# A change to a kernel

A Trainium2 kernel in Tile. Each change is traced through the code before it is run; then its result is given, and at the end why.

## The inputs

From the reference program:

~~~python
D_MODEL = 1024
BATCH = 1
SEQ = 1024
DEPTH = 2
CHUNK = 64
LEFT_CHUNKS = 8
BAND_CHUNKS = LEFT_CHUNKS + 1
N_HEADS = 16
HEAD_DIM = D_MODEL // N_HEADS
REL_CLIP = 128
LRU_WIDTH = ((4 * D_MODEL // 3 + 127) // 128) * 128
N_LRU_BLOCKS = 16
LRU_BLOCK = LRU_WIDTH // N_LRU_BLOCKS
LRU_C = 8.0
CONV_WIDTH = 4
D_FF = 4 * D_MODEL
N_A_LAYERS = DEPTH // 2
N_B_LAYERS = DEPTH - N_A_LAYERS
EPS = 1e-6
kernel_name = "yoco_rglru_chunk_relbias_trunk"
_drawn_inputs = setup_inputs
def setup_inputs(seed: int = 0) -> dict:
    key = jax.random.key(seed)
    ks = jax.random.split(key, 32)
    f32 = jnp.float32
    D, W = D_MODEL, LRU_WIDTH
    def nrm(k, shape, fan_in):
        return jax.random.normal(k, shape, f32) * (fan_in ** -0.5)
    u = jax.random.uniform(ks[10], (N_A_LAYERS, W), f32, 0.9, 0.999)
    a0 = u ** (1.0 / LRU_C)
    lru_lambda = jnp.log(a0) - jnp.log1p(-a0)
    return {
        "x": jax.random.normal(ks[0], (BATCH, SEQ, D), f32),
        "c": jax.random.normal(ks[1], (BATCH, D), f32),
        "ada_w": nrm(ks[2], (DEPTH, D, 6 * D), D),
        "ada_b": 0.02 * jax.random.normal(ks[3], (DEPTH, 6 * D), f32),
        "norm1_g": 1.0 + 0.05 * jax.random.normal(ks[4], (DEPTH, D), f32),
        "norm2_g": 1.0 + 0.05 * jax.random.normal(ks[5], (DEPTH, D), f32),
        "mlp_w1": nrm(ks[6], (DEPTH, D, D_FF), D),
        "mlp_w2": nrm(ks[7], (DEPTH, D_FF, D), D_FF),
        "lru_w_in": nrm(ks[8], (N_A_LAYERS, D, 2 * W), D),
        "lru_conv_w": nrm(ks[9], (N_A_LAYERS, CONV_WIDTH, W), CONV_WIDTH),
        "lru_conv_b": 0.02 * jax.random.normal(ks[11], (N_A_LAYERS, W), f32),
        "lru_gate_a_w": nrm(ks[12], (N_A_LAYERS, N_LRU_BLOCKS, LRU_BLOCK, LRU_BLOCK), LRU_BLOCK),
        "lru_gate_a_b": 0.02 * jax.random.normal(ks[13], (N_A_LAYERS, W), f32),
        "lru_gate_x_w": nrm(ks[14], (N_A_LAYERS, N_LRU_BLOCKS, LRU_BLOCK, LRU_BLOCK), LRU_BLOCK),
        "lru_gate_x_b": 0.02 * jax.random.normal(ks[15], (N_A_LAYERS, W), f32),
        "lru_lambda": lru_lambda,
        "lru_w_out": nrm(ks[16], (N_A_LAYERS, W, D), W),
        "kv_norm_g": 1.0 + 0.05 * jax.random.normal(ks[17], (D,), f32),
        "kv_ada_w": nrm(ks[18], (D, 2 * D), D),
        "kv_ada_b": 0.02 * jax.random.normal(ks[19], (2 * D,), f32),
        "kv_w": nrm(ks[20], (D, 2 * D), D),
        "k_norm_g": 1.0 + 0.05 * jax.random.normal(ks[21], (HEAD_DIM,), f32),
        "attn_w_q": nrm(ks[22], (N_B_LAYERS, D, D), D),
        "q_norm_g": 1.0 + 0.05 * jax.random.normal(ks[23], (N_B_LAYERS, HEAD_DIM), f32),
        "rel_bias": 0.5 * jax.random.normal(ks[24], (N_B_LAYERS, N_HEADS, 2 * REL_CLIP + 1), f32),
        "attn_w_o": nrm(ks[25], (N_B_LAYERS, D, D), D),
    }
def setup_inputs(seed=0):
    import zlib
    import numpy as np
    out = dict(_drawn_inputs(seed))
    spreads = {}
    factors = {'lru_gate_a_b': 8.0,
     'lru_gate_x_b': 8.0,
     'kv_norm_g': 7.375,
     'kv_ada_b': 8.0,
     'k_norm_g': 8.0,
     'attn_w_q': 2.73,
     'q_norm_g': 8.0,
     'rel_bias': 5.07}
    for name, (base, spread) in spreads.items():
        noise = np.random.default_rng([zlib.crc32(name.encode()), seed]).standard_normal(out[name].shape)
        drawn = base * np.exp(spread * noise) if base else spread * noise
        out[name] = __import__('jax').numpy.asarray(drawn.astype(out[name].dtype))
    for name, factor in factors.items():
        out[name] = (out[name] * factor).astype(out[name].dtype)
    return out
~~~

## The kernel

This version passes the check below. Parts that the changes do not touch are left out, as marked.

~~~python
from contextlib import ExitStack
import concourse.bass as bass
import concourse.tile as tile
from concourse import mybir
from concourse.masks import make_identity
from concourse._compat import with_exitstack
F32 = mybir.dt.float32
F32R = mybir.dt.float32r
AF = mybir.ActivationFunctionType
ALU = mybir.AluOpType
AX = mybir.AxisListType.X
S = 1024
D = 1024
KD = 8
W = 1408
NT = 11
BLK = 88
NH = 16
HD = 64
EPS = 1e-6
HALF = 512
BIG = 1e30
def _done(t):
    return [b for b in range(W // BLK) if (b * BLK + BLK - 1) // 128 == t]
def _pieces(b):
    lo, hi = b * BLK, b * BLK + BLK
    for t in range(lo // 128, (hi - 1) // 128 + 1):
        a, z = max(lo, t * 128), min(hi, t * 128 + 128)
        yield t, slice(a - t * 128, z - t * 128), slice(a - lo, z - lo)
_VEC = {}
# ... lines 31 to 37 left out
NVEC = _off
STEPS = range(16)
PROD = [(0, 0, "B11", 0, True), (0, 1, "T1", 1, True), (1, 0, "T2", 0, False),
        (1, 1, "B22", 1, False), (2, 1, "B21", 2, True), (2, 0, "T3", 0, False),
        (3, 0, "T4", 0, False)]
HID = ["B11", "T2", "T1", "B22", "B21", "T3", "T4", "B12"]
HLOADS = [("B11", "T1"), ("T2", "B22"), ("B21", "T3"), ("T4",)]
NAMES = [x[2] for x in PROD]
class Stream:
    def __init__(self, nc, slot, wh, ws):
        self.nc, self.slot, self.wh, self.ws, self.ns = nc, slot, wh, ws, 7
        self.items = []
        self.loaded = self.raw = self.ring = self.pos = self.now = 0
        self.queue = {"p": [], "w": [], "a": [], "u": []}
        self.live = {"w": 0, "a": 0, "u": 0}
        self.cap = {"w": 8, "a": 0, "u": 3}
        self.lag = {"p": 4, "w": 0, "a": 2, "u": 4}
        self.hold = None
        self.used = -1
        self.stop = ()
        self.timed = self.early = False
        self.stored = set()
        self.los, self.jobs = [], []
    def item(self, loads, parts, to="w", rows=128, raw=True, after=None, use=None,
             dep=None):
        it = dict(loads=loads, parts=parts, to=to, rows=rows, raw=raw, after=after, use=use, dep=dep,
                  n=len(self.items), at=0, op=[], left=1 if use else len(parts), need=[],
                  cost=sum(1 if one else 2 for _, _, one in parts))
        self.items.append(it)
        self.queue[to].append(it)
        return it
    def add(self, src, n, use=None):
        if use is None:
            return self.item([(0, n, src)], [(0, n, False)], rows=src.shape[0])
        prev = self.items[-1] if self.items else None
        return self.item([(0, n, src)], [], to="u", after=prev, use=lambda t: use(t[:, :n]))
    def add_quad(self, a11, a12, a21, a22, n, eng):
        both = (0, 2 * n, False)
        its = [self.item([(0, n, a11)], [both]), self.item([], [both]),
               self.item([(n, n, a12)], [both]),
               self.item([(0, n, a21), (n, n, a22)], [(n, n, True)])]
        def sums():
            x0, x1, x2, x3 = (it["st"] for it in its)
            a, b = slice(0, n), slice(n, 2 * n)
            for out, in0, in1, op in ((x0[:, b], x3[:, a], x3[:, b], ALU.add),
                                      (x2[:, a], x3[:, a], x0[:, a], ALU.subtract),
                                      (x1[:, a], x2[:, a], x3[:, b], ALU.add),
                                      (x1[:, b], x2[:, b], x1[:, a], ALU.subtract)):
                eng.tensor_tensor(out=out, in0=in0, in1=in1, op=op)
        pre = dict(its[3], parts=[], use=lambda t: sums(), left=1, raw=None, need=[its[3]], at=0)
        self.queue["p"].append(pre)
        for it in its:
            it["need"] = [pre]
        return its
    def load(self, most=None):
        while self.loaded < (len(self.items) if self.hold is None else self.hold):
            it = self.items[self.loaded]
            if most is not None and it["n"] >= most:
                return
            if it["dep"] is not None and it["dep"] not in self.stored:
                return
            if it["raw"]:
                if self.raw >= self.ns:
                    return
                self.raw += 1
            else:
                if self.live["u"] >= self.cap["u"]:
                    return
                self.live["u"] += 1
            it["ring"] = it["raw"] and self.ring < 7
            if it["ring"]:
                self.ring += 1
                st = self.ws.tile([128, 1024], F32, name=f"ws{it['n']}", tag="ws")
            else:
                st = self.slot()
            for o, n, src in it["loads"]:
                dst = st[: src.shape[0], o : o + n]
                if len(src.shape) == 3:
                    dst = dst.rearrange("p (a b) -> p a b", b=src.shape[2])
                self.nc.sync.dma_start(dst, src)
            it["st"], it["tick"] = st, self.now
            self.loaded += 1
    def ready(self, it, kind, most):
        if it["n"] >= self.loaded or (most is not None and it["n"] >= most):
            return False
        if any(x["left"] and x["raw"] is None for x in it["need"]):
            return False
        if self.timed:
            t = self.items[it["n"]]["tick"]
            if self.now < t + self.lag[kind]:
                return False
        elif it["after"] is not None and it["after"]["left"]:
            return False
        if it["use"]:
            return not self.timed or kind == "p" or self.used < self.now
        return self.live[it["to"]] + (1 if it["parts"][it["at"]][2] else 2) <= self.cap[it["to"]]
    def step(self, it):
        it["left"] -= 1
        if it["use"]:
            it["use"](it["need"][0]["st"] if it["raw"] is None else it["st"])
            self.used = self.now
            self.at(0 if self.early else 2, self.release, it)
        else:
            c0, n, one = it["parts"][it["at"]]
            rows, src = it["rows"], it["st"][: it["rows"], c0 : c0 + n]
            def tile(what):
                if it["to"] == "a":
                    return self.slot(F32R)
                return self.wh.tile([128, 1024], F32R, name=f"{what}{it['n']}", tag="wh")
            early, hi = self.early, tile("wh")
            hi, lo = (hi[:, 0:n], hi[:, n : 2 * n]) if one else (hi, tile("wl"))
            self.nc.scalar.activation(out=hi[:rows, :n], in_=src, func=AF.Copy)
            it["at"] += 1
            def low():
                self.nc.vector.tensor_tensor(
                    out=lo[:rows, :n], in0=src, in1=hi[:rows, :n].bitcast(F32), op=ALU.subtract)
                it["op"].append((hi, lo))
                it["hi"], it["lo"] = it["op"][0]
                if not early and len(it["op"]) == len(it["parts"]):
                    self.at(2, self.release, it)
            self.live[it["to"]] += 1 if one else 2
            if self.timed:
                self.los.append((self.now - 1, n / HALF, low))
            else:
                low()
            if early and not it["left"]:
                self.release(it)
    def release(self, it):
        if it["raw"]:
            self.raw -= 1
            self.ring -= it["ring"]
        elif it["raw"] is False:
            self.live["u"] -= 1
    def at(self, d, f, *a):
        if self.timed and d:
            self.jobs.append((self.now + d, f, a))
        else:
            f(*a)
    def run(self):
        while True:
            due = [x for x in self.jobs if x[0] <= self.now]
            if not due:
                return
            for x in due:
                self.jobs.remove(x)
                x[1](*x[2])
    def late(self, cost, low):
        if self.timed:
            self.los.append((self.now, cost, low))
        else:
            low()
    def flush(self, most=4):
        keep = []
        for low in self.los:
            if most <= 0 or low[0] == self.now:
                keep.append(low)
                continue
            most -= low[1]
            low[2]()
        self.los = keep
    def tick(self, most=4):
        self.run()
        self.flush(most)
        self.now += 1
        self.pump()
    def drain(self):
        while self.jobs or self.los:
            jobs, self.jobs = self.jobs, []
            for _, f, a in jobs:
                f(*a)
            los, self.los = self.los, []
            for low in los:
                low[2]()
    def pump(self, most=None):
        more = True
        while more:
            more = False
            self.load(most)
            for kind, q in self.queue.items():
                if q and kind not in self.stop and self.ready(q[0], kind, most):
                    more = True
                    self.step(q[0])
                    if not q[0]["left"]:
                        q.pop(0)
    def next(self):
        while self.items[self.pos]["to"] != "w":
            self.pos += 1
        it = self.items[self.pos]
        self.pos += 1
        assert self.timed or "hi" in it, "split not emitted"
        return it
    def free(self, to, n):
        self.live[to] -= n
        self.pump()
    def done(self, it):
        self.free(it["to"], it["cost"])
@with_exitstack
def trunk(ctx: ExitStack, tc: tile.TileContext, I, out, dbg=None, stop=None):
    nc = tc.nc
    V, A_, PE, G = nc.vector, nc.scalar, nc.tensor, nc.gpsimd
    cp = ctx.enter_context(tc.tile_pool(name="cp", bufs=1))
    ap_ = ctx.enter_context(tc.tile_pool(name="ap", bufs=38))
    whp = ctx.enter_context(tc.tile_pool(name="whp", bufs=8))
    wsp = ctx.enter_context(tc.tile_pool(name="wsp", bufs=7))
    pp = tc.tile_pool(name="pp", bufs=8, space=bass.MemoryType.PSUM)
    pools = {"b": pp.__enter__()}
    dp = ctx.enter_context(tc.tile_pool(name="dp", bufs=1, space=bass.MemoryType.DRAM))
    cnt = [0]
    def slot(dt=F32, tag="a", shape=(128, 1024)):
        cnt[0] += 1
        return ap_.tile(list(shape), dt, name=f"s{cnt[0]}", tag=tag)
    def bank(shape=(128, 512)):
        cnt[0] += 1
        return pools["b"].tile(list(shape), F32, name=f"b{cnt[0]}", tag="b")
    def hs(half):
        return slice(half * HALF, (half + 1) * HALF)
    def mm3(ps, ah, al, bh, bl, start, stop, more=False):
        PE.matmul(ps, ah, bh, start=start, stop=False, skip_group_check=more)
        PE.matmul(ps, ah, bl, start=False, stop=False, skip_group_check=more)
        return PE.matmul(ps, al, bh, start=False, stop=stop, skip_group_check=more).ins
    def split(src, hi, lo):
        A_.activation(out=hi, in_=src, func=AF.Copy)
        V.tensor_tensor(out=lo, in0=src, in1=hi.bitcast(F32), op=ALU.subtract)
    vec = cp.tile([128, NVEC], F32, name="vec")
    nc.scalar.dma_start(vec, I["vecs"])
    def vc(n, i=0, w=1):
        o = _VEC[n][0] + i
        return vec[:, o : o + w]
    ident = cp.tile([128, 128], F32, name="ident")
    make_identity(nc, ident)
    ones = cp.tile([128, 128], F32, name="ones")
    G.memset(ones, 1.0)
    cb = cp.tile([128, 1024], F32, name="cb")
    mods = [cp.tile([128, 48], F32, name=f"mod{l}") for l in range(2)]
    kvmod = cp.tile([128, 16], F32, name="kvmod")
    aa = cp.tile([128, 40], F32, name="aa")
    ws = Stream(nc, slot, whp, wsp)
    def ada_use(dst, bias, after=None):
        def use(t):
            V.tensor_tensor_reduce(out=t, in0=t, in1=cb, op0=ALU.mult, op1=ALU.add, scale=1.0,
                                   scalar=bias, accum_out=dst)
            if after is not None:
                after()
        return use
    def gain(i, mod, j, g, m, w):
        V.scalar_tensor_tensor(out=aa[:, i * 8 + m : i * 8 + m + w],
                               in0=mod[:, j * 8 + m : j * 8 + m + w], scalar=1.0, in1=g,
                               op0=ALU.add, op1=ALU.mult)
    def ada_items(src, dst, bias, j, row, gi=None, g=None):
        its = []
        for m in range(8):
            after = None
            if g is not None and m == 7:
                after = lambda: gain(gi, dst, j, vc(g, 0, 8), 0, 8)
            its.append((src[row + m], 1024,
                        ada_use(dst[:, j * 8 + m : j * 8 + m + 1], vc(bias, row + m), after)))
        return its
    ada = I["ada"]
    def part(l, j):
        gi, g = {1: (2 * l, f"n1g{l}"), 4: (2 * l + 1, f"n2g{l}")}.get(j, (None, None))
        return ada_items(ada[l], mods[l], f"ab{l}", j, j * 8, gi, g)
    rest = part(0, 2) + part(0, 4) + part(0, 3) + part(0, 5)
    def some(n):
        for _ in range(n):
            if rest:
                ws.add(*rest.pop(0))
    def gate_item(bs):
        for b in bs:
            if b % 4 == 0:
                ws.add(I["gates"][b // 4], 8 * BLK)
    def w_in(*us):
        for u in us:
            ws.add(I["w_in"][u], 1024)
# ... lines 311 to 321 left out
    ygd = dp.tile([NT, 128, S], F32, name="ygd")
    ygits = []
    def yg_items(n):
        for _ in range(n):
            k = len(ygits)
            ygits.append(ws.item([(0, S, ygd[k])], [(0, HALF, True), (HALF, HALF, True)], to="a",
                                 dep=k))
    def w_out(c, j):
        kn = 4 if c else 3
        ws.add(I["w_out"][c * 4 + j][:, : kn * 256], kn * 256)
# ... lines 332 to 346 left out
    hid = dp.tile([16, 128, 8, HALF], F32, name="hid")
    hitems = {}
    assert len(rest) == 72
    def ada_late(n):
        for _ in range(n):
            if rest:
                src, _n, use = rest.pop(0)
                ws.item([(0, 1024, src)], [], to="u", raw=False, use=use)
    def hid_item(l, what):
        (p, nm), n = what[0], len(what)
        v, p = p, p % 16
        if n == 1:
            src = hid[p][:, HID.index(nm) : HID.index(nm) + 1]
        elif what[1][0] == v:
            i, d = HID.index(nm), HID.index(what[1][1]) - HID.index(nm)
            src = hid[p][:, i : i + d + 1 : d]
        else:
            src = hid[p : p + 2, :, HID.index(nm)].rearrange("a p b -> p a b")
        it = ws.item([(0, n * HALF, src)], [(x * HALF, HALF, True) for x in range(n)], to="a")
        for x, w in enumerate(what):
            hitems[(l, *w)] = (it, x)
    def mlp_units(l):
        for f in range(4):
            ws.add(I["w1"][l][f], 1024)
        for q in range(2, 16):
            u, v = I["w1"][l][2 * q], I["w1"][l][2 * q + 1]
            ws.add_quad(u[:, :512], u[:, 512:], v[:, :512], v[:, 512:], 512, V)
            ada_late(0 if l or q == 2 else 2 if q in (3, 15) else 3)
        for s in STEPS[: 16 if l else 15]:
            def quad(s):
                c = slice(s * 128, s * 128 + 512)
                ws.add_quad(*(I["w2"][l][s % 4][x][:, c] for x in range(4)), 512,
                            G if s > 1 else V)
            if s == 0:
                for nm in NAMES:
                    hid_item(l, [(0, nm), (1, nm)])
                    hid_item(l, [(2, nm), (3, nm)])
                    if nm == "B11":
                        quad(0)
            else:
                quad(s)
            if l or s < 14:
                if s < 15:
                    for nms in HLOADS:
                        hid_item(l, [(s + 4, nm) for nm in nms])
        if l == 0:
            for e in range(2):
                ws.add(I["w2t"][e], 1024)
            hid_item(l, [(18, "B11"), (18, "B12")])
            hid_item(l, [(18, "B22"), (18, "B21")])
            hid_item(l, [(16, "B12"), (17, "B12")])
            hid_item(l, [(15, "B12")])
# ... lines 399 to 407 left out
    ws.hold = len(ws.items)
# ... lines 409 to 411 left out
    class Norm:
        def __init__(self, h, a, sh):
            self.h, self.a, self.sh = h, a, sh
            self.acc = None
            self.r = slot()
            self.hh, self.hl = [None] * KD, [None] * KD
        def sq(self, k, cols, lag=1):
            n = cols.stop - cols.start
            if self.acc is None:
                self.acc = slot()
            if k == 0:
                A_.activation(out=self.acc[:, cols], in_=self.h[k][:, cols], func=AF.Square)
            else:
                t = slot()
                A_.activation(out=t[:, :n], in_=self.h[k][:, cols], func=AF.Square)
                ws.at(lag, lambda: V.tensor_tensor(out=self.acc[:, cols], in0=self.acc[:, cols],
                                                   in1=t[:, :n], op=ALU.add))
        def mm(self, half, ps=None):
            ps = ps or bank()
            for j in range(4):
                o = half * HALF + j * 128
                PE.matmul(ps[:, j : j + 1], self.acc[:, o : o + 128], ones[:, 0:1], start=True,
                          stop=True)
            cnt[0] += 1
            q = cp.tile([128, 16], F32, name=f"q{cnt[0]}", tag="q", bufs=2)
# ... lines 437 to 445 left out
        def bc(self, half, ps=None):
            ps = ps or bank()
            PE.matmul(ps, ones, self.dg[:, :HALF], start=True, stop=True)
            A_.activation(out=self.r[:, hs(half)], in_=ps, func=AF.Copy)
        def mod(self, half, ks):
            modulate(self, ks, half, self.h, self.r, self.a, self.sh)
# ... lines 452 to 465 left out
    class NormS(Norm):
        def __init__(self, h, a, sh):
            super().__init__(h, a, sh)
            self.op = {}
            cnt[0] += 1
            self.dram = dp.tile([KD, 128, S], F32, name=f"hsp{cnt[0]}")
        def sq(self, k, cols, lag=1):
            nc.sync.dma_start(self.dram[k][:, cols], self.h[k][:, cols])
            super().sq(k, cols, lag)
        def mod(self, half, ks):
            ts = [self.h[k][:, hs(half)] for k in ks]
            for k, t in zip(ks, ts):
                V.scalar_tensor_tensor(out=t, in0=t, scalar=self.a[:, k : k + 1],
                                       in1=self.r[:, hs(half)], op0=ALU.mult, op1=ALU.mult)
            def parts():
                for k, t in zip(ks, ts):
                    A_.activation(out=t, in_=t, func=AF.Identity, bias=self.sh[:, k : k + 1])
                    self.part(t, f"B{1 + k // 4}{1 + half}", k % 4)
            ws.at(1, parts)
        def part(self, src, name, k):
            o = slot(F32R)
            hi, lo = o[:, :HALF], o[:, HALF:]
            A_.activation(out=hi, in_=src, func=AF.Copy)
            def low():
                V.tensor_tensor(out=lo, in0=src, in1=hi.bitcast(F32), op=ALU.subtract)
                self.op[name, k] = (hi, lo)
            ws.late(1, low)
        def sums(self, k):
            assert all((f"B{a}{b}", k) in self.op for a in (1, 2) for b in (1, 2))
            x, y = self.h[k], self.h[k + 4]
            a, b = hs(0), hs(1)
            for out, in0, in1 in ((y[:, b], x[:, b], y[:, b]), (x[:, b], x[:, b], x[:, a]),
                                  (x[:, a], x[:, a], y[:, b]), (y[:, a], y[:, a], x[:, a])):
                V.tensor_tensor(out=out, in0=in0, in1=in1, op=ALU.subtract)
            for src, nm in ((x[:, b], "T1"), (x[:, a], "T2"), (y[:, b], "T3"), (y[:, a], "T4")):
                ws.at(1, self.part, src, nm, k)
    def rsqrt(v, s, y, u):
        A_.activation(out=s, in_=v, func=AF.Sqrt)
        V.reciprocal(out=y, in_=s)
        V.tensor_tensor(out=u, in0=y, in1=y, op=ALU.mult)
        V.tensor_tensor(out=u, in0=u, in1=v, op=ALU.mult)
        V.tensor_scalar(out=u, in0=u, scalar1=-0.5, scalar2=1.5, op0=ALU.mult, op1=ALU.add)
        V.tensor_tensor(out=y, in0=y, in1=u, op=ALU.mult)
    def proj(it, half, hh, hl):
        ps = bank()
        for k in range(KD):
            c = slice(k * 128, (k + 1) * 128)
            mm3(ps, it["hi"][:, c], it["lo"][:, c], hh[k][:, hs(half)], hl[k][:, hs(half)],
                k == 0, k == KD - 1)
        return ps
    class Quads:
        def __init__(self):
            self.late = None
        def product(self, x, its, bk, n, mov, read, after):
            w, e, nm, b, new = PROD[x]
            it = its[w]
            for k in range(n):
                c = slice((e * n + k) * 128, (e * n + k) * 128 + 128)
                mh, ml = mov[nm, k]
                mm3(bk[b], it["hi"][:, c], it["lo"][:, c], mh, ml, new and k == 0, k == n - 1,
                    True)
            read(x, bk[b])
            ws.flush()
            after(x)
            if x in (1, 3, 5, 6):
                ws.live["w"] -= it["cost"]
            ws.now += 1
            ws.pump()
        def end(self):
            if self.late is not None:
                late, self.late = self.late, None
                self.product(6, *late)
        def step(self, *a):
            a = (a[0], [bank() for _ in range(3)], *a[1:])
            for x in range(6):
                self.product(x, *a)
                if x == 1:
                    self.end()
            self.late = a
    def tail(its, body, nrm):
        for n, it in enumerate(its):
            for m in body(n, it, 0):
                if nrm:
                    nrm.sq(m, hs(0))
        for n, it in enumerate(its):
            for m in body(n, it, 1):
                if nrm:
                    nrm.sq(m, hs(1))
            ws.done(it)
            if nrm:
                if n == 0:
                    nrm.mm(0)
                elif n == 1:
                    nrm.bc(0)
                    nrm.mod(0, (0, 1))
                elif n < len(its) - 1:
                    nrm.mod(0, (2, 3, 4))
                else:
                    nrm.mod(0, range(5 if n == 3 else 2, KD))
    def head(k, nrm, more=False):
        if more and k < 4:
            nrm.mod(0, (k + 4,))
        if k == 1:
            nrm.mm(1)
        elif k == 2:
            nrm.bc(1)
            ws.at(1, nrm.mod, 1, (0, 1))
            ws.at(2, nrm.mod, 1, (2, 3))
        elif k == 4:
            nrm.mod(1, (4, 5))
            ws.at(1, nrm.mod, 1, (6, 7))
    def dump(name, tiles):
        if dbg and name in dbg:
            for k, t in enumerate(tiles):
                nc.sync.dma_start(dbg[name][k], t if t.dtype == F32 else t.bitcast(F32))
    order = ExitStack()
# ... lines 582 to 584 left out
    def load_x(half):
        for k in range(KD):
            nc.sync.dma_start(xt[k][:, hs(half)], I["xT"][k][:, hs(half)])
    def load_ada(k):
        for j in (1, 0):
            t = slot()
            nc.sync.dma_start(t, ada[0][j * 8 + k])
            st.append(t)
# ... lines 593 to 604 left out
    sp = cp.tile([128, 8 * 16], F32, name="sp")
# ... lines 606 to 627 left out
    def ada_k(k):
        for j in (1, 0):
            ada_use(mods[0][:, j * 8 + k : j * 8 + k + 1], vc("ab0", j * 8 + k))(st.pop(0))
        gain(0, mods[0], 1, vc("n1g0", k), k, 1)
    def sq_b(*ks):
        for k in ks:
            n1.sq(k, hs(1))
    def normed(half, *ks):
        for k in ks:
            V.tensor_tensor(out=xt[k][:, hs(half)], in0=xt[k][:, hs(half)],
                            in1=n1.r[:, hs(half)], op=ALU.mult)
    def moded(k, half):
        if n1.hh[k] is None:
            n1.hh[k], n1.hl[k] = slot(F32R), slot(F32R)
        t, hi = (a[k][:, hs(half)] for a in (xt, n1.hh))
        A_.activation(out=t, in_=t, func=AF.Identity, scale=n1.a[:, k : k + 1],
                      bias=n1.sh[:, k : k + 1])
        A_.activation(out=hi, in_=t, func=AF.Copy)
    def lows(k, half):
        t, hi, lo = (a[k][:, hs(half)] for a in (xt, n1.hh, n1.hl))
        V.tensor_tensor(out=lo, in0=t, in1=hi.bitcast(F32), op=ALU.subtract)
# ... lines 649 to 670 left out
    def products(us, half, k):
        c = slice(k * 128, (k + 1) * 128)
        for u in us:
            if callable(first[u]):
                first[u] = first[u]()
            if pss[u][half] is None:
                pss[u][half] = bank()
            it = first[u]
            mm3(pss[u][half], it["hi"][:, c], it["lo"][:, c], hh[k][:, hs(half)],
                hl[k][:, hs(half)], k == 0, k == KD - 1)
# ... lines 681 to 722 left out
    ws.timed = True
    ws.lag["w"] = 2
    at = ws.at
    def tick():
        ws.tick(2)
    xc, xb, yg, ym, xraw, R = {}, {}, {}, {}, {}, {}
    def gelu(t, pss):
        yg[t] = slot()
        for half, ps in enumerate(pss):
            A_.activation(out=yg[t][:, hs(half)], in_=ps, func=AF.Gelu_apprx_tanh)
    def xr_out(t, half, ps):
        if half == 0:
            xraw[t], xc[t] = slot(), slot()
        A_.activation(out=xc[t][:, hs(half)], in_=ps, func=AF.Identity,
                      scale=vc("cw", 3 * NT + t), bias=vc("cb", t))
        A_.activation(out=xraw[t][:, hs(half)], in_=ps, func=AF.Copy)
    def conv(t):
        xr, y = xraw.pop(t), xc[t]
        for d in (1, 2, 3):
            V.scalar_tensor_tensor(out=y[:, d:], in0=xr[:, : S - d],
                                   scalar=vc("cw", (3 - d) * NT + t), in1=y[:, d:],
                                   op0=ALU.mult, op1=ALU.add)
    def copies(t):
        for b in _done(t):
            x = slot()
            for u, ps, bs in _pieces(b):
                G.dma_start(x[bs], xc[u][ps])
            xb[b] = [x]
    def split_hi(t):
        for b in _done(t):
            hi = slot(F32R)
            A_.activation(out=hi[:BLK], in_=xb[b][0][:BLK], func=AF.Copy)
            xb[b].append(hi)
    def split_lo(t):
        for b in _done(t):
            x, hi = xb[b]
            lo = slot(F32R)
            V.tensor_tensor(out=lo[:BLK], in0=x[:BLK], in1=hi[:BLK].bitcast(F32),
                            op=ALU.subtract)
            xb[b].append(lo)
    def conved(t):
        conv(t)
        at(1, copies, t)
        late = t > 2
        at(4 if late else 3, split_hi, t)
        at(5 if late else 4, split_lo, t)
# ... lines 769 to 772 left out
        it = gunit[0]
# ... lines 774 to 788 left out
    def tanhs(bs):
        for b in bs:
            R[b].append(slot()[:BLK])
            A_.activation(out=R[b][2], in_=R[b][0], func=AF.Tanh, scale=n4[:BLK, b : b + 1])
    def roots(bs):
        for b in bs:
            R[b].append(slot()[:BLK])
            A_.activation(out=R[b][3], in_=R[b][2], func=AF.Sqrt)
        for b in bs:
            r = R[b][0]
            A_.activation(out=r, in_=r, func=AF.Exp, scale=n8[:BLK, b : b + 1])
    def scan(b):
        r, x, tau, v = R.pop(b)
        V.scalar_tensor_tensor(out=v, in0=r, scalar=1.0, in1=v, op0=ALU.add, op1=ALU.mult)
        V.scalar_tensor_tensor(out=r, in0=r, scalar=1.0, in1=tau, op0=ALU.add, op1=ALU.mult)
        V.tensor_scalar(out=r, in0=r, scalar1=-1.0, scalar2=1.0, op0=ALU.mult, op1=ALU.add)
        at(1, scan2, b, r, x, tau, v)
    def scan2(b, r, x, tau, v):
        V.tensor_tensor(out=v, in0=v, in1=x, op=ALU.mult)
        V.tensor_tensor_scan(out=tau, data0=r, data1=v, initial=0.0, op0=ALU.mult, op1=ALU.add)
        at(1, ycopy, b, tau)
    def ycopy(b, tau):
        for u, ps, bs in _pieces(b):
            if u not in ym:
                ym[u] = slot()
            G.dma_start(ym[u][ps], tau[bs])
            if ps.stop == 128:
                at(2, gated, u)
    def gated(u):
        y, g = ym.pop(u), yg.pop(u)
        V.tensor_tensor(out=g, in0=g, in1=y, op=ALU.mult)
        at(1, nc.sync.dma_start, ygd[u], g)
        at(3, ws.stored.add, u)
    def recur(bs):
        for b in bs:
            gates(b)
        tanhs(bs)
        roots(bs)
        for n, b in enumerate(bs):
            at(3 + 2 * n, scan, b)
# ... lines 829 to 841 left out
    def xr(t):
        proj2(ws.next(), lambda half, ps: xr_out(t, half, ps))
        conved(t)
    def gate(t):
        pss = []
        proj2(ws.next(), lambda half, ps: pss.append(ps))
        at(0, gelu, t, pss)
# ... lines 849 to 854 left out
    for it in first[1:]:
# ... lines 856 to 874 left out
    def load_h(n):
        for _ in range(n):
            h.append(slot())
            nc.sync.dma_start(h[-1], I["xT"][len(h) - 1])
# ... lines 879 to 881 left out
    def part_of(ps, it, e, half, ys, first, last):
        n = len(ys)
        for k, y in enumerate(ys):
            s = slice(k * 256 + e * 128, k * 256 + e * 128 + 128)
            gh, gl = y["op"][half]
            mm3(ps, it["hi"][:, s], it["lo"][:, s], gh, gl, first and k == 0, last and k == n - 1)
    def into_h(m, half, ps):
        V.scalar_tensor_tensor(out=h[m][:, hs(half)], in0=ps, scalar=g1[:, m : m + 1],
                               in1=h[m][:, hs(half)], op0=ALU.mult, op1=ALU.add)
    chunks = [(half, e) for half in range(2) for e in range(2)]
    for j in range(4):
# ... lines 893 to 896 left out
        for c, ys in enumerate((ygits[:3], ygits[3:7])):
            for ps, (half, e) in zip(pss, chunks):
                part_of(ps, its[c], e, half, ys, c == 0, c == 1)
                if c:
                    into_h(2 * j + e, half, ps)
                elif j == 0 and half == 0:
                    load_h(2)
                tick()
# ... lines 905 to 908 left out
    ws.cap["a"] = 8
    its = [ws.next() for _ in range(4)]
    def chunk(j, half, e):
        m, ps = 2 * j + e, bank()
        part_of(ps, its[j], e, half, ygits[7:], True, True)
        into_h(m, half, ps)
        at(int(m < KD - 1), n2.sq, m, hs(half), int(m < KD - 2))
# ... lines 916 to 919 left out
    for j in range(4):
        for e in range(2):
            chunk(j, 1, e)
            n = 2 * j + e
            if n == 1:
                n2.mm(0)
            elif n == 3:
                n2.bc(0)
            elif n > 3:
                n2.mod(0, (n - 4,))
            ws.tick()
# ... lines 931 to 935 left out
    if stop == "mixer":
        return
    def mlp(l, h, nrm, nxt, last=None):
        with ExitStack() as given:
            if l:
                given.enter_context(tc.manual_schedule())
            ws.timed = ws.early = True
            h = mlp_body(l, h, nrm, nxt, last)
            ws.drain()
            ws.timed = ws.early = False
        if l == 0:
            order.close()
        return h
    def mlp_body(l, h, nrm, nxt, last):
        g2 = mods[l][:, 40:48]
        def store(p, ca, cb_):
            f = "p (a b) -> p a b"
            def squares():
                nc.scalar.dma_start(hid[p][:, 0:8:7], ca.rearrange(f, a=2))
                nc.scalar.dma_start(hid[p][:, 3:5], cb_.rearrange(f, a=2))
            def sums():
                a, b = hs(0), hs(1)
                for out, in0, in1 in ((cb_[:, a], ca[:, b], cb_[:, a]),
                                      (ca[:, b], ca[:, b], ca[:, a]),
                                      (ca[:, a], ca[:, a], cb_[:, a]),
                                      (cb_[:, b], cb_[:, b], ca[:, a])):
                    V.tensor_tensor(out=out, in0=in0, in1=in1, op=ALU.subtract)
            def rest_():
                nc.scalar.dma_start(hid[p][:, 1:3], ca.rearrange(f, a=2))
                nc.scalar.dma_start(hid[p][:, 5:7], cb_.rearrange(f, a=2))
            for d, job in zip((2, 4, 13) if p == 14 else (6, 8, 13) if p == 15 else (2, 4, 8),
                              (squares, sums, rest_)):
                ws.at(d, job)
        def relu2(t, src=None):
            A_.activation(out=t, in_=t if src is None else src, func=AF.Relu)
            A_.activation(out=t, in_=t, func=AF.Square)
        its = [ws.next() for _ in range(4)]
        ps = [bank() for _ in its]
        hk = [(slot(), slot()) for _ in range(2)]
        place = {(0, 0): (0, 0), (0, 1): (0, 1), (1, 1): (1, 0), (1, 0): (1, 1)}
        def out(f, half, ps):
            x, y = place[f % 2, half]
            t = hk[f // 2][x][:, hs(y)]
            relu2(t, ps)
        def plain(ps, it, k, half):
            c = slice(k * 128, (k + 1) * 128)
            mh, ml = nrm.op[f"B{1 + k // 4}{1 + half}", k % 4]
            mm3(ps, it["hi"][:, c], it["lo"][:, c], mh, ml, k == 0, k == KD - 1)
        ws.ns = 6
        for k in range(KD + 1):
            for f, it in enumerate(its):
                for x in ([k] if k < KD else []) if f < 3 else [6, 7] if k == KD else range(k - 2, k - 1):
                    if x >= 0:
                        plain(ps[f], it, x, 0)
            ws.flush()
            head(k, nrm, l == 0)
            ws.stop = ("p",) if k < 5 else ()
            if k == 7:
                for f in range(3):
                    out(f, 0, ps[f])
            elif k == 8:
                out(3, 0, ps[3])
                nrm.sums(0)
            if k:
                ws.tick()
        for f, it in enumerate(its):
            ps = bank()
            for k in range(KD):
                plain(ps, it, k, 1)
                if k == 3:
                    if f < 3:
                        nrm.sums(f + 1)
                    ws.tick()
            out(f, 1, ps)
            ws.done(it)
            if f % 2:
                store(f // 2, *hk[f // 2])
            ws.tick()
        ws.ns = 7
        h = [None] * KD
        def reload(*ks):
            for k in ks:
                h[k] = slot()
                nc.sync.dma_start(h[k], nrm.dram[k])
        quads = Quads()
        for p in range(2, 16):
            ca, cb_ = slot(), slot()
            spots = (ca[:, hs(0)], cb_[:, hs(0)], ca[:, hs(1)], ca[:, hs(1)], ca[:, hs(0)],
                     cb_[:, hs(0)], cb_[:, hs(1)])
            def read(x, ps, spots=spots):
                t = spots[x]
                if x < 3:
                    A_.activation(out=t, in_=ps, func=AF.Copy)
                elif x < 6:
                    V.tensor_tensor(out=t, in0=t, in1=ps, op=ALU.add)
                    ws.at(1, relu2, t)
                else:
                    relu2(t, ps)
            def after(x, p=p, ca=ca, cb_=cb_):
                ws.run()
                if x == 6:
                    store(p, ca, cb_)
                if (p, x) == (15, 0):
                    ws.lag["p"] = 2
                if p == 15:
                    ws.cap["a"] = 4 * x + 4
                    if x == 3:
                        reload(0, 1)
            quads.step([ws.next() for _ in range(4)], 4, nrm.op, read, after)
        if nxt is not None:
            nxt.h = h
        def add(m, half, ps):
            t = h[m][:, hs(half)]
            V.scalar_tensor_tensor(out=t, in0=ps, scalar=g2[:, m : m + 1], in1=t, op0=ALU.mult,
                                   op1=ALU.add)
        finals = []
        def final():
            while finals:
                m, half = finals.pop(0)
                if last is not None:
                    last(h, (m,), half)
                else:
                    nxt.sq(m, hs(half))
        def operand(p, nm):
            it, x = hitems[l, p, nm]
            return it["op"][x]
        class Operands:
            def __init__(self, s):
                self.s = s
            def __getitem__(self, at):
                return operand(self.s + at[1], at[0])
        for s in STEPS[: 16 if l else 15]:
            m1, m2 = 2 * (s % 4), 2 * (s % 4) + 1
            spots = ((m1, 0), (m2, 1), (m1, 1), (m1, 1), (m1, 0), (m2, 1), (m2, 0))
            def read(x, ps, s=s, spots=spots):
                final()
                add(*spots[x], ps)
                if s > 11 and x > 2:
                    finals.append(spots[x])
            def after(x, s=s):
                ws.run()
                if x == 3 and s < 3:
                    reload(2 + 2 * s, 3 + 2 * s)
                if x == 6 and s in (1, 9):
                    ws.ns = 8 if s == 1 else 7
                if s < 15:
                    ws.live["a"] -= 4 if l == 0 and s == 14 and NAMES[x][0] == "T" else 1
            quads.step([ws.next() for _ in range(4)], 4, Operands(s), read, after)
        quads.end()
        final()
        ws.ns = 7
        if l == 0:
            its = [ws.next() for _ in range(2)]
            kinds = (("B11", "B21"), ("B12", "B22"))
            def plain2(ps, e, half, ks):
                for k in ks:
                    c = slice(k * 128, (k + 1) * 128)
                    mh, ml = operand(15 + k // 2, kinds[half][k % 2])
                    mm3(ps, its[e]["hi"][:, c], its[e]["lo"][:, c], mh, ml, k == 0, k == KD - 1)
            for e in range(2):
                ps = bank()
                plain2(ps, e, 0, range(4))
                final()
# ... lines 1099 to 1102 left out
                ws.tick()
            ps = bank()
            plain2(ps, 0, 1, range(4))
            nxt.mm(0)
# ... lines 1107 to 1112 left out
            nxt.mod(0, (0, 1, 2))
            ps = bank()
            plain2(ps, 1, 1, range(KD))
            ws.done(its[1])
# ... lines 1117 to 1127 left out
    hsp = dp.tile([KD, 128, S], F32, name="hsp")
# ... lines 1129 to 1133 left out
    ssq = cp.tile([128, 2, 8, 16], F32, name="ssq")
    def tokens_out(dst, sq, g, t, ps):
        for p in range(4):
            A_.activation(out=dst[4 * g + p][:, t * 128 : (t + 1) * 128],
                          in_=ps[:, p * 128 : (p + 1) * 128], func=AF.Copy)
        if sq is not None:
            x = slot()
            A_.activation(out=x[:, :HALF], in_=ps, func=AF.Square)
            V.tensor_reduce(out=ssq[:, sq, t, 8 * g : 8 * g + 8],
                            in_=x[:, :HALF].rearrange("p (n d) -> p n d", n=8), axis=AX, op=ALU.add)
# ... lines 1144 to 1159 left out
    def kvmodulate(ks):
        for half in range(2):
            modulate(KV, ks, half, h, n3.r, aa[:, 32:40], kvmod[:, 0:8])
# ... lines 1163 to 1167 left out
    rqk = cp.tile([128, 2, 8, 16], F32, name="rqk")
    gqk, gk = (cp.tile([128, HD], F32, name=n) for n in ("gqk", "gk"))
# ... lines 1170 to 1200 left out
    pp = tc.tile_pool(name="pa", bufs=4, space=bass.MemoryType.PSUM)
    ps2 = tc.tile_pool(name="ps2", bufs=2, space=bass.MemoryType.PSUM)
# ... lines 1203 to 1213 left out
        def view(t):
            return t.rearrange("p (n q) -> p n q", n=4)
# ... lines 1216 to 1221 left out
    LAY = {1: (0, 0), 0: (0, 1), 2: (1, 0), 3: (1, 1), 5: (2, 0), 4: (2, 1)}
    prep = {}
    def prepare(hd, part):
        p, e = hd // 2, hd % 2
        res = prep.setdefault(hd, {})
        if part < 2:
            nm, src = (("k", kt_), ("q", qt))[part]
            dup = wsp.tile([128, 1024], F32 if part == 0 else F32R, name=f"d{nm}{hd}", tag="ws")
# ... lines 1230 to 1240 left out
            hi = whp.tile([128, 1024], F32R, name=f"t{nm}{hd}", tag="wh")
            if nm == "k":
                lo = whp.tile([128, 1024], F32R, name=f"l{nm}{hd}", tag="wh")
# ... lines 1244 to 1258 left out
        v2 = whp.tile([128, 1024], F32R, name=f"v{hd}", tag="wh")
# ... lines 1260 to 1272 left out
    def widths(i):
        return 128 * min(3, max(0, i - 1))
    def scores(hd, j):
        R = prep[hd]
        bn = bns[hd % 2]
        ptile = []
        sm = cp.tile([128, 8], F32, name=f"sm{hd}_{j}", tag="sm", bufs=4)
        for e in range(2):
# ... lines 1281 to 1284 left out
            sc = pools["s"].tile([128, 1024], F32, name=f"sc{cnt[0]}", tag="s")
# ... lines 1286 to 1333 left out
    def values(hd, j, n):
        R = prep[hd]
# ... lines 1336 to 1366 left out
    N = len(todo)
    LAG = 3
# ... lines 1369 to 1386 left out
    pp = ctx.enter_context(tc.tile_pool(name="pz", bufs=8, space=bass.MemoryType.PSUM))
# ... lines 1388 to 1393 left out
    def oproj(m, it, half):
        ps = proj(it, half, oh, ol)
        V.scalar_tensor_tensor(out=h[m][:, hs(half)], in0=ps, scalar=g1b[:, m : m + 1],
                               in1=h[m][:, hs(half)], op0=ALU.mult, op1=ALU.add)
        return [m]
    for m in range(4):
        it = ws.next()
# ... lines 1401 to 1407 left out
    def last(h, ms, half):
        for m in ms:
            nc.sync.dma_start(out[m][:, hs(half)], h[m][:, hs(half)])
    mlp(1, h, n4_, None, last)
def layouts(inputs):
    import numpy as np
    g = {k: np.asarray(v) for k, v in inputs.items()}
    C = np.ascontiguousarray
    L = {}
    L["xT"] = C(g["x"][0].T.reshape(8, 128, 1024))
    def col(v):
        return v.reshape(-1, 128).T
    def blk(v):
        a = np.zeros((128, 16), np.float32)
        a[:BLK] = v.reshape(16, BLK).T
        return a
    v = np.zeros((128, NVEC), np.float32)
    def put(n, a):
        o, w = _VEC[n]
        assert a.shape == (128, w), (n, a.shape)
        v[:, o : o + w] = a
# ... lines 1429 to 1445 left out
    def units(w, k, n):
        kk, nn = w.shape
        return w.reshape(kk // (128 * k), k, 128, nn // n, n).transpose(0, 3, 2, 1, 4).reshape(
            -1, 128, k * n)
# ... lines 1450 to 1461 left out
    def grouped(w):
        u = units(w, 2, 512)
        return u.reshape(4, -1, 128, 1024).transpose(1, 0, 2, 3).reshape(-1, 128, 1024)
# ... lines 1465 to 1471 left out
OUT = (8, 128, 1024)
TCARGS = dict(schedule_with_timeline_sim=True)
def kernel(**inputs):
# ... lines 1475 to 1478 left out
    L = layouts(inputs)
    nc = _bacc.Bacc("TRN2", target_bir_lowering=False, num_devices=1, dynamic_dma_scratch_size=1024)
    arrays, I = {}, {}
    for n, a in L.items():
        arrays[f"in_{n}_dram"] = a
        I[n] = nc.dram_tensor(f"in_{n}_dram", a.shape, mybir.dt.from_np(a.dtype),
                              kind="ExternalInput").ap()
    out = nc.dram_tensor("out_0_dram", OUT, F32, kind="ExternalOutput").ap()
# ... lines 1487 to 1492 left out
~~~

## The check

Each version is built for the chip and then run in the instruction-level simulator with its race detector on. The run must end, and the outputs must be finite and agree with the reference within bounds. A version can fail by a data race, a semaphore race, a deadlock, NaN or inf, wrong values, a read of memory that it has not written, or a refusal by the build. The simulator fills memory that was never written with NaN and refuses most reads of bytes that still belong to an earlier tile. Tile gives a tile its slot at its first write; tiles of one tag take their slots in the order in which the code first writes them, while other ready work may be reordered; a deadlock over slots is found when the kernel is built.

## Change 1, to the kernel above

~~~diff
--- before.py
+++ after.py
@@ -55,7 +55,7 @@
         self.hold = None
         self.used = -1
         self.stop = ()
-        self.timed = self.early = False
+        self.timed = self.early = self.strict = False
         self.stored = set()
         self.los, self.jobs = [], []
     def item(self, loads, parts, to="w", rows=128, raw=True, after=None, use=None,
@@ -89,6 +89,10 @@
         for it in its:
             it["need"] = [pre]
         return its
+    def interleave(self, n):
+        q = self.queue["w"]
+        a, b = q[-n : -n // 2], q[-n // 2 :]
+        q[-n:] = [x for two in zip(a, b) for x in two]
     def load(self, most=None):
         while self.loaded < (len(self.items) if self.hold is None else self.hold):
             it = self.items[self.loaded]
@@ -134,6 +138,10 @@
     def step(self, it):
         it["left"] -= 1
         if it["use"]:
+            if it["raw"] is None and self.strict:
+                los, self.los = self.los, []
+                for low in los:
+                    low[2]()
             it["use"](it["need"][0]["st"] if it["raw"] is None else it["st"])
             self.used = self.now
             self.at(0 if self.early else 2, self.release, it)
@@ -371,7 +379,8 @@
         for q in range(2, 16):
             u, v = I["w1"][l][2 * q], I["w1"][l][2 * q + 1]
             ws.add_quad(u[:, :512], u[:, 512:], v[:, :512], v[:, 512:], 512, V)
-            ada_late(0 if l or q == 2 else 2 if q in (3, 15) else 3)
+            ada_late(0 if l or q in (2, 14, 15) else 2 if q == 3 else 4 if q < 9 else 3)
+        ws.interleave(8)
         for s in STEPS[: 16 if l else 15]:
             def quad(s):
                 c = slice(s * 128, s * 128 + 512)
@@ -383,7 +392,9 @@
                     hid_item(l, [(2, nm), (3, nm)])
                     if nm == "B11":
                         quad(0)
-            else:
+                    elif nm == "T3":
+                        quad(1)
+            elif s > 1:
                 quad(s)
             if l or s < 14:
                 if s < 15:
@@ -542,6 +553,18 @@
                 if x == 1:
                     self.end()
             self.late = a
+        def pair(self, *two):
+            two = [(a[0], [bank(), bank(), None], *a[1:]) for a in two]
+            for x in (0, 2, 4):
+                for n, a in enumerate(two):
+                    if x == 4:
+                        a[1][2] = bank()
+                    self.product(x, *a)
+                    self.product(x + 1, *a)
+                    if x == 0 and n == 0:
+                        self.end()
+            self.product(6, *two[0])
+            self.late = two[1]
     def tail(its, body, nrm):
         for n, it in enumerate(its):
             for m in body(n, it, 0):
@@ -951,7 +974,10 @@
         def store(p, ca, cb_):
             f = "p (a b) -> p a b"
             def squares():
-                nc.scalar.dma_start(hid[p][:, 0:8:7], ca.rearrange(f, a=2))
+                if l == 0 and p in (0, 1, 2, 15):
+                    nc.scalar.dma_start(hid[p][:, 0:8:7], ca.rearrange(f, a=2))
+                else:
+                    nc.scalar.dma_start(hid[p][:, 0:1], ca[:, hs(0)].unsqueeze(1))
                 nc.scalar.dma_start(hid[p][:, 3:5], cb_.rearrange(f, a=2))
             def sums():
                 a, b = hs(0), hs(1)
@@ -963,7 +989,7 @@
             def rest_():
                 nc.scalar.dma_start(hid[p][:, 1:3], ca.rearrange(f, a=2))
                 nc.scalar.dma_start(hid[p][:, 5:7], cb_.rearrange(f, a=2))
-            for d, job in zip((2, 4, 13) if p == 14 else (6, 8, 13) if p == 15 else (2, 4, 8),
+            for d, job in zip({12: (2, 3, 4), 13: (2, 3, 4), 14: (2, 4, 10), 15: (6, 8, 13)}.get(p, (2, 4, 8)),
                               (squares, sums, rest_)):
                 ws.at(d, job)
         def relu2(t, src=None):
@@ -1017,8 +1043,9 @@
             for k in ks:
                 h[k] = slot()
                 nc.sync.dma_start(h[k], nrm.dram[k])
+        ws.strict = True
         quads = Quads()
-        for p in range(2, 16):
+        def hidden(p):
             ca, cb_ = slot(), slot()
             spots = (ca[:, hs(0)], cb_[:, hs(0)], ca[:, hs(1)], ca[:, hs(1)], ca[:, hs(0)],
                      cb_[:, hs(0)], cb_[:, hs(1)])
@@ -1041,7 +1068,10 @@
                     ws.cap["a"] = 4 * x + 4
                     if x == 3:
                         reload(0, 1)
-            quads.step([ws.next() for _ in range(4)], 4, nrm.op, read, after)
+            return [ws.next() for _ in range(4)], 4, nrm.op, read, after
+        for p in range(2, 14):
+            quads.step(*hidden(p))
+        quads.pair(hidden(14), hidden(15))
         if nxt is not None:
             nxt.h = h
         def add(m, half, ps):
@@ -1077,7 +1107,7 @@
                 if x == 3 and s < 3:
                     reload(2 + 2 * s, 3 + 2 * s)
                 if x == 6 and s in (1, 9):
-                    ws.ns = 8 if s == 1 else 7
+                    ws.ns, ws.strict = 8 if s == 1 else 7, False
                 if s < 15:
                     ws.live["a"] -= 4 if l == 0 and s == 14 and NAMES[x][0] == "T" else 1
             quads.step([ws.next() for _ in range(4)], 4, Operands(s), read, after)
~~~

### Trace

1. Hunks in order.
 - `strict` flag on `Stream`.
 - `interleave(n)`: permutes the tail of `queue["w"]`.
 - `step`: under `strict`, pending `los` are emitted before a quad's `sums`.
 - `mlp_units`: new `ada_late` counts (tag `a` slots), `ws.interleave(8)`, `quad(1)` moved after the `T3` items.
 - `Quads.pair`: two hidden groups share PSUM tag `b`, three banks each.
 - `store`: column `B12` of `hid` is written only for some p; new delays.
 - `hidden(p)` replaces the loop body; 14 and 15 go to `pair`.
 - `strict` is cleared at s in (1, 9).

2. Interleave. When `ws.interleave(8)` runs, the last eight `w` entries are the quads for q=14 and q=15, since ada items go to `u`. `-n // 2` is -4, so a = quad 14 and b = quad 15. The result is 14i0, 15i0, 14i1, 15i1, 14i2, 15i2, 14i3, 15i3. `self.items` is unchanged, so `ws.next()` in `hidden(14)` and then `hidden(15)` still yields the correct fours. `pair` consumes w = 0, 0, 1, 1, 2, 2 alternately, then 14's w=3, and 15's w=3 late. The orders agree.

3. Ada counts. Old: 0 + 2 + 11·3 + 2 = 37. New: q=3 gives 2, q=4..8 give 20, q=9..13 give 15, total 37. No ada item now stands between quads 14 and 15. With four in a group, `cap["u"]` of 3 delays the fourth by at least the lag of 4 ticks. A group can load about one seven-tick cycle before the next quad's last raw load, so that delay is absorbed.

4. Can a product meet an item without `"hi"`? Count ticks from 13x0 = t0: 12x6 t2; 13x2..x5 t3..t6; 14x0,x1 t7,t8; 13x6 t9; 15x0,x1 t10,t11; 14x2,x3 t12,t13; 15x2,x3 t14,t15; 14x4,x5 t16,t17; 15x4,x5 t18,t19; 14x6 t20; s0x0,x1 t21,t22; 15x6 t23.
 Raw slots: `ns` is 7 and two quads need 8, but 14i0 splits at t1 and releases early, so 15i3 loads with tick 2. `lag["p"]` is 4, so 15's `sums` run in the pump after t5 (now = 6).
 `wh` counts: after t4 live is 5, so 15i0 (2) makes 7 at t5. Releases then admit 14i1 at t6, 15i1 at t8, 14i2 at t9 (live 8), 15i2 at t11, and 14i3 and 15i3 at t13. They are needed at t10, t12, t14, t16, t18, t20 and t23. Each low is flushed one product later, in time.

5. Do the hid items, which hold raw slots while `cap["a"]` is low, starve quad 0? After t5 raw is 6, so the first B11 item loads; the second follows at t6, q0i0 at t8, q0i1 at t9. At t10 `after(0)` of p=15 sets the cap to 4, both B11 items split, and q0i2 and q0i3 load. `lag["p"]` is 2 from then on. Quad 0's first split comes near t15 and is needed at t21.
 Next, `quad(1)` sits behind T3. Caps go 8 at t11, 12 at t14, 16 at t15, 20 at t18, 24 at t19. T1, T2, B22, B21 and T3 split as these arrive; q1i0 to q1i3 load between t17 and t19. Its sums run near t21, its first split after t22, and s1x0 is at about t28. T4 loads near t19, finishes its splits at cap 28 (t23), and is read at s0x6 near t30. Nothing starves.

6. Can V block behind its own later instruction? An early release lets the load DMA of 15i3 be emitted before 14i0's `low`, and the first write of 15i1, in 15's `sums`, waits for 14i0's tile. If 15's `sums` on V preceded that `low`, in-order V would hang in layer 1's manual order. `step` now runs every entry of `self.los` first when `it["raw"] is None and self.strict`, and the ordinary flush at t2 has already emitted it. The drained lows have their `hi` emitted, and `self.live` has counted their `wh` slots, so draining opens no new wait. Clearing the flag at s=1 returns to the former behaviour after the interleaved region.

7. PSUM. The first writes run 13b0..b2, 14b0, 14b1, 15b0, 15b1, 14b2, 15b2, then s0's three. 13's last matmul is emitted at t9, before 15b0's first write. At most 13's b0 plus four are live there, and later six, against 8 bufs. Even under strict rotation, 15b2 takes 13b0's slot, s0b0 and s0b1 take 13's other two, and s0b2 takes 14b0's, whose last use is at t20, before s0x4. No wait goes forward.
 Accumulation: x=2 uses `new` False in 14b0 while 15's groups lie in other banks. The Trainium skill's PSUM page says a `first_mm` clears only its own 2 KiB bank, so the partial sums survive. Each `read` precedes the next matmul on that bank in code, so Tile orders them.

8. Tag `a` has 38 slots. `nrm.op` holds 28 in the hidden products (B12 is dead after `plain`). At t10 the pairs `ca`/`cb_` of 13, 14 and 15 make 34. 12's rest was emitted at t6 through `(2, 3, 4)`, and 13's at t13. Late ada slots number at most 3, giving 37, and they are mostly spent by then.
 B11's operands end at 15x0, so the `4*x+4` cap replaces only freed slots, since 15 still comes last for each x. `reload(0, 1)` at t15: 28 + 4 + 2 = 34. At s0x3 (t25): 28 + 4 + 4 = 36. 14's rest is due at 20+10 = 30, before s1x3 at t32, where 28 + 2 + 6 = 36. 15's rest is due at 36, before s2x3 at t39. The extra slot for `ns` 8 starts at s1x6 (t37), after that. It fits.

9. Is any `hid` element read unwritten? B12 (index 7) is now written only for `l == 0 and p in (0, 1, 2, 15)`. Readers: `NAMES` and `HLOADS` contain no B12. The layer-0 tail reads 18, 16, 17 and 15, that is p%16 = 2, 0, 1, 15. The sets agree, and layer 1 has no such reader. Slices like `hid[p][:, i : i + d + 1 : d]` pick two listed names: B11/T1 are 0 and 2, T2/B22 are 1 and 3, B21/T3 are 4 and 5. None of these three pairs reaches 7.
 The new DMA moves `ca[:, hs(0)].unsqueeze(1)`, [128,1,512], to `hid[p][:, 0:1]`, the same shape. Whether the AP class offers `unsqueeze` is not printed; that is a small build risk.

10. Store timing. 14x5's relu2 is due at now 18 and `store` is called at t20, so the squares are final. 15x5's is due at 20, with `store` at t23. The shorter `(2, 3, 4)` makes V's `sums` wait for the square DMAs, which are emitted earlier on the scalar queue and wait on finished relus; no cycle. Loads of p = 12..15 are emitted for s = 8..11, long after every rest.

11. Closures and state. `hidden` binds p, ca and cb_ per call, and `after(15, x=6)` is reached from `quads.end()` in s=0 through `self.late = two[1]`. That tuple has its third bank filled and the same length as `step`'s. `self.end()` in the pair runs 13's x6 once, after 14x1.

12. Weighing: nothing found breaks order, capacity or coverage. The riskiest new access is 15i0's split, which needs eight raw tiles through seven slots; it closes on the early `self.release(it)` of 14i0 together with the strict drain before `sums`. Remaining doubt lies in slot timing in left-out parts and in `unsqueeze`. The forecast is a pass.

Verdict before the run: it passes the check (chance of passing: 85 in 100).

### Result

The version passed the check.

## Why change 1 passed

A near version deadlocked:

~~~text
DeadlockException: Deadlock detected!
Tile ws187_5873 (needed by I-5962, InstTensorTensor from kernel.py::86) is waiting for a slot of tag 'ws' of pool 'wsp' (bufs=7); all of that tag's slots are held by ws175_5658, ws186_5848, ws188_5878, ws189_5904, ws190_5909, ws191_5915, ws192_5938.
If the tiles on a line above must be live at the same time, raise bufs= for their tag or give some of them another tag.
  line 1518, in kernel: with _tile.TileContext(nc, **TCARGS) as tc:
~~~

From that version to this one:

~~~diff
--- before.py
+++ after.py
@@ -1073,5 +1073,4 @@
             quads.step(*hidden(p))
         quads.pair(hidden(14), hidden(15))
-        ws.strict = False
         if nxt is not None:
             nxt.h = h
@@ -1109,5 +1108,5 @@
                     reload(2 + 2 * s, 3 + 2 * s)
                 if x == 6 and s in (1, 9):
-                    ws.ns = 8 if s == 1 else 7
+                    ws.ns, ws.strict = 8 if s == 1 else 7, False
                 if s < 15:
                     ws.live["a"] -= 4 if l == 0 and s == 14 and NAMES[x][0] == "T" else 1
~~~

The place that breaks most easily is `quad(1)`, which this change moves to just after the `T3` items. Under `early`, `step` calls `self.release(it)` while the item's `low` still waits in `self.los`. The count `raw` then admits further loads, although the low tensor_tensor has yet to read the old tile. The second item of a quad has no load, so its tile takes its slot only at its first write in `sums`.

The near version cleared `strict` right after `quads.pair(hidden(14), hidden(15))`. Its message has ws187 needing a slot for a tensor_tensor, all seven held by ws175, ws186 and ws188 to ws192. By item order, 186 to 189 are likely layer 0's `quad(1)`, 190 to 192 the items behind it, and 175 the last item of `quad(0)`. Counting 187 makes eight tiles against `ns` 7, so 175 was already released in the count; its `low`, likely held back by the flush budget, came after `sums`.

Now `ws.ns, ws.strict = 8 if s == 1 else 7, False` leaves `strict` set through s=0, so `step` empties `self.los` before those sums. The rule, slot at first write and seven per tag, comes from the check's text and the message.

On a chip. No chip run of this version is shown, and a pass in the simulator leaves that open.

The trace in hindsight. The forecast was right. Step 6 decided it: it found the mechanism, a `low` emitted behind later `sums`, and the drain under `strict`. It tied this to quads 14 and 15 and to "layer 1's manual order", though, while the item numbers in the message likely lie in layer 0. The near version also kept `strict` through the pair and still deadlocked, so the place that needed the later clearing is the sums of `quad(1)`, which step 5 itself put "near t21", at s0x0.

Step 12 is false in naming "15i0's split" as the riskiest access; the near run puts it at ws187, likely item 1 of `quad(1)`. Step 5's "Nothing starves" did not test the tag `ws` slots there.

The counts of steps 3, 7 and 8 recount correctly. The pass settles the `unsqueeze` doubt and the slot timing for this build.

To carry over. When a counter releases a tile before its last reader is emitted, check every later group whose tile takes its slot at a first write on that reader's engine, and keep the drain active until the last such moved group, not just through the interleaved pair.
